# A change to a kernel

A Trainium2 kernel in raw Bass. Each change is traced through the code before it is run; then its result is given, and at the end why.

## The inputs

From the reference program:

~~~python
D_MODEL = 1024
BATCH = 1
SEQ = 256
DEPTH = 1
HEAD_DIM = 64
DIL_PAIRS = ((128, 1), (512, 4), (2048, 16))
DIL_HEADS_PER_GROUP = 4
DIL_HEADS = DIL_HEADS_PER_GROUP * len(DIL_PAIRS)
DIL_WIDTH = DIL_HEADS * HEAD_DIM
DIL_OUT_WIDTH = DIL_HEADS_PER_GROUP * HEAD_DIM
SWA_WINDOW = 128
SWA_Q_HEADS = 8
SWA_KV_HEADS = 2
SWA_Q_WIDTH = SWA_Q_HEADS * HEAD_DIM
SWA_KV_WIDTH = SWA_KV_HEADS * HEAD_DIM
ROPE_THETA = 500000.0
ROPE_DIM = HEAD_DIM // 4
D_FF = 4 * D_MODEL
BLOCK = 128
EPS = 1e-6
NEG = -1e30
IN_SIZES = (DIL_WIDTH, DIL_WIDTH, DIL_WIDTH, SWA_Q_WIDTH, SWA_KV_WIDTH, SWA_KV_WIDTH, D_MODEL, D_MODEL)
IN_WIDTH = sum(IN_SIZES)
DEPTH_2 = 2
MIX_WIDTH = D_MODEL
DIFF_WIDTH = MIX_WIDTH // 2
DIFF_HEADS = DIFF_WIDTH // (2 * HEAD_DIM)
SWA_WIDTH = MIX_WIDTH - DIFF_WIDTH
SWA_Q_HEADS_2 = SWA_WIDTH // HEAD_DIM
SWA_GROUP = SWA_Q_HEADS_2 // SWA_KV_HEADS
WINDOW = 128
D_FF_2 = ((8 * D_MODEL // 3 + 127) // 128) * 128
ROPE_THETA_2 = 10000.0
LN_EPS = 1e-5
def setup_inputs(seed=0):
    out = dict(first_inputs(seed))
    for name, value in second_inputs(seed + 1).items():
        if name != "x":
            out[name + "_2"] = value
    return out
def setup_inputs(seed=0):
    import zlib
    import numpy as np
    out = dict(_drawn_inputs(seed))
    spreads = {}
    factors = {'ln1_g': 8.0,
     'q_norm_a': 8.0,
     'k_norm_a': 8.0,
     'q_norm_b': 8.0,
     'k_norm_b': 8.0,
     'sinks': 64.0,
     'ln2_g': 9.488,
     'diff_lambda_2': 2.891,
     'diff_subln_g_2': 8.0,
     'swa_sink_2': 64.0}
    for name, (base, spread) in spreads.items():
        noise = np.random.default_rng([zlib.crc32(name.encode()), seed]).standard_normal(out[name].shape)
        drawn = base * np.exp(spread * noise) if base else spread * noise
        out[name] = __import__('jax').numpy.asarray(drawn.astype(out[name].dtype))
    for name, factor in factors.items():
        out[name] = (out[name] * factor).astype(out[name].dtype)
    return out
~~~

## The kernel

This version passes the check below. Parts that the changes do not touch are left out, as marked.

~~~python
import math
from contextlib import ExitStack
import numpy as np
import concourse.bass as bass
from concourse import mybir
P = 128
# ... lines 7 to 12 stand in the diff
DIL_W = 768
DIL_G, DIL_SLOTS = 3, 4
V1, QB1, KB1, VB1, QKV1 = 2 * DIL_W, 3 * DIL_W, 3 * DIL_W + 512, 3 * DIL_W + 640, 3 * DIL_W + 768
FF1 = 4 * DM
# ... lines 17 to 19 left out
LAYERS = 2
KV = 2
ALPHA = (2.0 * LAYERS) ** 0.25
EPS1, EPS2 = 1e-6, 1e-5
LAMBDA_INIT = [0.8 - 0.6 * math.exp(-0.3 * l) for l in range(LAYERS)]
# ... lines 25 to 34 left out
BW = 512
UB = 4 * BW
# ... lines 37 to 48 left out
FFN_S = FF2 // FFN_H
# ... lines 50 to 52 left out
U_MLP = U_WOUT1 + 4
# ... lines 54 to 57 left out
L_UNITS = L_FFN2 + 3 * FFN_S
U_ALL = U_LAYER + LAYERS * L_UNITS
UNITS = 16
XT1 = 3
# ... lines 62 to 64 left out
XT_BANKS, XT_BANKS_MIX = (4, 5, 6, 7), (6, 7, 2, 3)
# ... lines 66 to 72 left out
DIFF_SCORES = {9 + 2 * j: HALF + 2 * j for j in range(4)}
DIFF_TURNS = {13 + 2 * j: HALF + 2 * j for j in range(4)}
DIFF_OUTS = {15 + 2 * j: HALF + 2 * j for j in range(4)}
ATT_HI = {0: 6, 2: 7, 4: 8, 6: 9, 8: 10, 10: 11, 16: 12, 17: 13, 19: 14}
# ... lines 77 to 82 stand in the diff
def mlp_down(s):
    return U_MLP + (4 * s + 4 if s < MLP_S - 1 else 4 * s + 2)
def up_index(g):
    return g - 1 if g < MLP_S else g - 2 - (g - MLP_S) // FFN_S
# ... lines 87 to 94 left out
FIRST_RING, RING = (0, 1, 2, 3, 4), (2, 3, 5, 6, 0, 1)
SLOT_OF = [FIRST_RING[u % 5] if u < U_MLP else RING[(u - U_MLP) % 6] for u in range(U_ALL)]
def earlier(u):
    return max((v for v in range(u) if SLOT_OF[v] == SLOT_OF[u]), default=None)
# ... lines 99 to 109 left out
def build(nc, x, positions, ln1_g, w_in, q_norm_a, k_norm_a, q_norm_b, k_norm_b, sinks, w_branch_a,
# ... lines 111 to 125 left out
    out_r = out[0].rearrange("(t p) n -> p t n", p=P)
    ctx = ExitStack()
    with ctx:
# ... lines 129 to 132 left out
        def sem(name):
            return ctx.enter_context(nc.semaphore(name))
        KB = 1024
# ... lines 136 to 146 left out
        wlo = [sb(f"wlo{j}", [P, UB], F32R, at=a) for j, a in enumerate(raw_at)]
        whi = [sb(f"whi{j}", [P, UB], F32R, at=a) for j, a in enumerate(hi_at)]
        xres = sb("xres", [P, TT, DM], at=at_xres)
        xt_both = sb("xt_both", [P, 2, KD, TOK], F32R, at=at_xt)
        xt_hi, xt_lo = xt_both[:, 0], xt_both[:, 1]
        ht_hi = [sb(f"ht_hi{j}", [P, BW // P, TOK], F32R, at=a) for j, a in enumerate((at_ht, at_spare))]
        ht_lo = [sb(f"ht_lo{j}", [P, BW // P, TOK], F32R, at=a + 4 * KB) for j, a in enumerate((at_ht, at_spare))]
        ln_g = sb("ln_g", [P, DM], at=at_ln)
        ln_b = sb("ln_b", [P, DM], at=at_ln + 4 * KB)
# ... lines 156 to 167 left out
        squares = sb("squares", [P, TT, DM], at=at_att)
        cent = sb("cent", [P, TT, DM], at=at_att + 16 * KB)
# ... lines 170 to 185 left out
        def little(name, shape, dt=F32):
            at = where[0]
            where[0] += -(-math.prod(shape[1:]) * (2 if dt == BF16 else 4) // 32) * 32
            assert where[0] <= at_xres
            return sb(name, shape, dt, at)
        mask = little("mask", [P, 6, TOK], BF16)
        ident = little("ident", [P, P])
# ... lines 193 to 202 left out
        sinb = little("sinb", [P, TT, ROPES])
        half = little("half", [P, 24])
        ssum = little("ssum", [P, 24])
# ... lines 206 to 211 stand in the diff
        g_cols = little("g_cols", [P, KD])
        top = little("top", [P, 4, 2])
        ntop = little("ntop", [P, 4, 2])
        nsink = little("nsink", [P, 4, 2])
        scratch = little("scratch", [P, 1])
# ... lines 217 to 220 left out
        sink2 = little("sink2", [P, LAYERS, 8])
        neg_sink2 = little("neg_sink2", [P, LAYERS, 8])
        dlam = little("dlam", [P, LAYERS, 4, HD])
        dprod = little("dprod", [P, LAYERS, 2, HD])
        dsum = little("dsum", [P, LAYERS, 2])
        dexp = little("dexp", [P, LAYERS, 2])
        lam = little("lam", [P, LAYERS])
# ... lines 228 to 233 left out
        ps = ctx.enter_context(nc.psum_tensor("ps", [P, 8, BW], F32))
# ... lines 235 to 245 left out
        used = sem("used")
        x_loaded = [sem(f"x_loaded{t}") for t in range(TT)]
        const_loaded = sem("const_loaded")
        g_loaded = sem("g_loaded")
# ... lines 250 to 259 left out
        xt_src = sem("xt_src")
# ... lines 261 to 293 left out
        ht_hi_done = sem("ht_hi_done")
        ht_lo_done = sem("ht_lo_done")
        res_ready = sem("res_ready")
        mean_ready = sem("mean_ready")
# ... lines 298 to 303 stand in the diff
        def load(sp, u, dst, src):
            if EARLIER[u] is not None:
                sp.wait_ge(used, EARLIER[u] + 1)
            sp.dma_start(dst, src).then_inc(loaded[SLOT_OF[u]], 32)
        def rows_of(u, k=4):
            return raw[SLOT_OF[u]][:, :].rearrange("p (k n) -> p k n", k=k)
# ... lines 310 to 312 left out
        def load_rows(sp, u, src):
            load(sp, u, rows_of(u, 2), src)
        def load_columns(sp, u, w, col):
            load(sp, u, rows_of(u, KD), w[:, :, col:col + BW // 2])
        def load_ffn_in(sp, u, w, s):
# ... lines 318 to 321 left out
            for j in range(2):
                if EARLIER[u + j] is not None:
                    sp.wait_ge(used, EARLIER[u + j] + 1)
                for c in range(2):
                    sp.dma_start(rows_of(u + j)[:, :, c * FFN_H:(c + 1) * FFN_H],
                                 w[:, 4 * j:4 * j + 4, c * FF2 + s * FFN_H:c * FF2 + (s + 1) * FFN_H]
                                 ).then_inc(loaded[SLOT_OF[u + j]], 16)
        def load_branch_b(sp, u, j):
            if EARLIER[u] is not None:
                sp.wait_ge(used, EARLIER[u] + 1)
            for r in range(KV):
                sp.dma_start(rows_of(u, 2)[r * HD:(r + 1) * HD, :, :],
                             wb_r[r, :, 2 * j:2 * j + 2, :]).then_inc(loaded[SLOT_OF[u]], 16)
        def load_window_rows(sp, u, l, col):
            if EARLIER[u] is not None:
                sp.wait_ge(used, EARLIER[u] + 1)
            for r in range(KV):
                row = BW + r * 4 * HD
                sp.dma_start(rows_of(u)[r * HD:(r + 1) * HD, :, :],
                             w_out_2[l, row:row + 4 * HD, col:col + BW].rearrange("(g d) n -> d g n", d=HD)
                             ).then_inc(loaded[SLOT_OF[u]], 16)
        def load_ln(sp, n, l, j):
            if j == 1:
                sp.wait_ge(o_ready, UNITS * (l + 2))
            sp.wait_ge(xt_src, 4 * n + 4)
            sp.dma_start(ln_g[:, :], ln_g_2[l, j, :].partition_broadcast(P)).then_inc(g_loaded, 16)
            sp.dma_start(ln_b[:, :], ln_b_2[l, j, :].partition_broadcast(P)).then_inc(g_loaded, 16)
# ... lines 349 to 361 left out
        def _(sp):
            sp.dma_start(xres[:, 0, :], x_r[:, 0, :]).then_inc(x_loaded[0], 16)
            sp.dma_start(g_rows[:, :], ln1_g[0, :].rearrange("(k p) -> k p", p=P)).then_inc(g_rows_loaded, 16)
            for u in range(2):
                sp.dma_start(rows_of(u)[:, 0:2, :], w_in_r[:, 4 * u:4 * u + 2, 0:BW]).then_inc(half_loaded[u], 16)
                sp.dma_start(rows_of(u)[:, 2:4, :], w_in_r[:, 4 * u + 2:4 * u + 4, 0:BW]).then_inc(loaded[SLOT_OF[u]], 32)
            sp.dma_start(xres[:, 1, :], x_r[:, 1, :]).then_inc(x_loaded[1], 16)
# ... lines 369 to 375 left out
            sp.dma_start(ln_g[:, :], ln2_g[0, :].partition_broadcast(P)).then_inc(g_loaded, 16)
            for s in range(MLP_S):
                if s == 1:
                    sp.wait_ge(xt_src, 8)
# ... lines 380 to 389 left out
            for l in range(LAYERS):
                u, n = U_LAYER + L_UNITS * l, XT1 + 4 * l
# ... lines 392 to 396 left out
                load_strip(sp, u + L_PROJ + P_DV, w_in2_r[l], DV2)
                for h in range(2):
                    load_window_rows(sp, u + L_WOUT + h, l, h * BW)
# ... lines 400 to 411 stand in the diff
                cols, k = slice(b * BW, (b + 1) * BW), 4 * (u % 2) + b
                m = act.activation(whi[j][:, cols], raw[j][:, cols], ACT.Copy, scale=g_cols[:, k:k + 1])
            return m
        def scaled_lo(dve, u, blocks):
            j = SLOT_OF[u]
            for b in blocks:
                cols, k = slice(b * BW, (b + 1) * BW), 4 * (u % 2) + b
                m = dve.scalar_tensor_tensor(wlo[j][:, cols], raw[j][:, cols], g_cols[:, k:k + 1],
                                             whi[j][:, cols].bitcast(F32), ALU.mult, ALU.subtract)
            return m
        def half_split_hi(act, u, h):
            act.wait_ge(half_loaded[u] if h == 0 else loaded[SLOT_OF[u]], 16 if h == 0 else 32)
# ... lines 424 to 427 left out
        def split_hi(act, u):
# ... lines 429 to 433 left out
            act.activation(whi[j][:, :], raw[j][:, :], ACT.Copy).then_inc(hi_done, 1)
        def split_lo(dve, u):
# ... lines 436 to 440 left out
            dve.tensor_tensor(wlo[j][:, :], raw[j][:, :], whi[j][:, :].bitcast(F32), ALU.subtract).then_inc(lo_done, 1)
# ... lines 442 to 451 left out
        def rotate(eng, x1, x2, cos, sin, t1, t2, t3, t4):
# ... lines 453 to 456 left out
            eng.drain()
            eng.tensor_tensor(x1, t1, t2, ALU.subtract)
            return eng.tensor_tensor(x2, t3, t4, ALU.add)
        def rsqrt(pool, dst, src, scale, eps, done):
            pool.tensor_scalar(dst, src, scale, eps, ALU.mult, ALU.add)
            pool.drain()
            pool.tensor_tensor(dst, dst, half[:, 0:dst.shape[-1]], ALU.pow).then_inc(done, 1)
        def norm_pool(pool, q):
            for t in range(TT):
                pool.wait_ge(var_ready, 2 * q + t + 1)
                rsqrt(pool, lrs[:, t:t + 1], mv[:, t, 1:2], 1.0 / DM, EPS2 / ALPHA ** 2, lrs_ready)
        def rms_pool(pool, i):
            for t in range(TT):
                pool.wait_ge(rms_sum, 2 * i + t + 1)
                rsqrt(pool, lrs[:, t:t + 1], mv[:, t, 1:2], 1.0 / DM, EPS1, rms_rstd)
        @block.gpsimd
        def _(pool):
            pool.memset(ident[:, :], 0.0)
            pool.drain()
# ... lines 476 to 481 stand in the diff
                pool.dma_start(pos_i[:, 0, :], positions.rearrange("a (t p) -> p (a t)", p=P)).then_inc(const_loaded, 16)
                pool.dma_start(pos_i[:, 1, :], positions_2.rearrange("a (t p) -> p (a t)", p=P)).then_inc(const_loaded, 16)
            for j, g in enumerate((q_norm_a, k_norm_a, q_norm_b, k_norm_b)):
# ... lines 485 to 489 left out
            for j, f in enumerate(INV_FREQ):
# ... lines 491 to 493 left out
            pool.drain()
            rms_pool(pool, 0)
            pool.drain()
            pool.tensor_scalar(hrs[:, :], lrs[:, :], 0.5, None, ALU.mult).then_inc(half_rstd, 1)
# ... lines 498 to 504 left out
            pool.drain().then_inc(mask_pool, 1)
            for i, (heads, _) in enumerate(NORMS):
                pool.wait_ge(head_ss, i + 1)
                rsqrt(pool, rstd[:, 0:heads], ssum[:, 0:heads], 1.0 / HD, EPS1, head_rstd)
            for s in range(S1_GATES, S1):
                pool.wait_ge(proj_out, 2 * s + 2)
                g = gates[:, :, (s - S1_GATES) * BW:(s - S1_GATES + 1) * BW]
                pool.tensor_scalar(g, g, 0.5, 0.5, ALU.mult, ALU.add).then_inc(gate_half, 1)
            rms_pool(pool, 1)
            for l in range(LAYERS):
                q = 3 * l
                norm_pool(pool, q)
                for j in range(HALF):
# ... lines 518 to 524 stand in the diff
                for p in range(at, at + n):
                    if p % KD == KD - 1:
                        reads.setdefault(i + 1, []).append((S1_SOLID + p // (2 * KD), p // KD % 2))
                at += n
            assert at == 2 * KD * (S1 - S1_SOLID)
            return reads
        def xt_bank(banks, t, b, m):
            return ps[:, banks[2 * t + b], 0:m * P].rearrange("p (k n) -> p k n", k=m)
        def xt_act(act, n, tiles=KD, toks=range(TT), banks=XT_BANKS, halves=range(2)):
            for t in toks:
                for b in halves:
                    m = min(4, tiles - 4 * b)
                    act.wait_ge(xt_tr, 4 * n + 2 * t + b + 1)
                    act.activation(xt_hi[:, 4 * b:4 * b + m, t * P:(t + 1) * P], xt_bank(banks, t, b, m),
# ... lines 539 to 541 left out
        def read_strip(act, done, parts, banks, func, scale):
            act.wait_ge(used, done)
            for t in range(TT):
                for col, width, dst in parts:
                    src, d = ps[:, banks[t], col:col + width], dst(t)
                    if len(d.shape) == 3:
                        src = src.rearrange("p (g d) -> p g d", d=HD)
# ... lines 549 to 572 left out
        def read_gate_tile(act, s, t):
# ... lines 574 to 576 left out
            else:
                act.wait_ge(used, 2 * s + 2)
            act.activation(gates[:, t, c:c + BW], ps[:, t, :], ACT.Tanh, scale=hrs[:, t:t + 1]).then_inc(proj_out, 1)
# ... lines 580 to 595 left out
        def pair_place(a, u):
            h, t = unit1(u)
            tok = slice(t * P, (t + 1) * P)
# ... lines 599 to 603 left out
        def exps(act, u):
            act.wait_ge(top_ready, u + 1)
            i, e = u % 4, ebuf1[u % 3]
            if u < HALF:
                w = width_of(u)
                act.activation(e[:, 0:w], e[:, 0:w], ACT.Exp, bias=ntop[:, i, 0:1],
                               accum_out=den[:, i, 0:1]).then_inc(e_ready, 1)
                return
            w = width_of(u) // KV
            for r in range(KV):
                o = act.activation(e[:, r * w:(r + 1) * w], e[:, r * w:(r + 1) * w], ACT.Exp,
                                   bias=ntop[:, i, r:r + 1], accum_out=den[:, i, r:r + 1])
            o.then_inc(e_ready, 1)
            g = unit1(u)[0]
            for r in range(KV):
                o = act.activation(esink[:, i, r:r + 1], sink1[:, g + 4 * r:g + 4 * r + 1], ACT.Exp,
                                   bias=ntop[:, i, r:r + 1])
# ... lines 621 to 627 left out
        def pair_act(act, u):
            act.wait_ge(o_ready, u + 2)
            dst, src = pair_place(0, u)
            act.activation(dst, src, ACT.Copy).then_inc(pair_hi, 1)
# ... lines 632 to 644 left out
        def layer_exps(act, l, f):
            act.wait_ge(top_ready, UNITS * (l + 1) + f + 1)
            i, e = f % 4, ebuf_of(f)
            for r in range(KV):
                if f < HALF:
                    n, src = TOK + 1, e[:, r, 0:TOK + 1]
                else:
                    n, src = TOK, layer_set(f)[:, r, :]
# ... lines 653 to 667 left out
        def layer_out_act(act, l, f):
            act.wait_ge(o_ready, UNITS * (l + 1) + f - f % 2 + 2)
            act.activation(rope[:, f % 4, 0:2 * HD], out_place(f), ACT.Square,
                           accum_out=dss[:, f - HALF:f - HALF + 1]).then_inc(o_act, 1)
# ... lines 672 to 678 left out
        def read_diff_v(act, l, u, t):
            if t == 0:
                act.wait_ge(dv_tile, l + 1)
            else:
                act.wait_ge(used, u + L_PROJ + P_ALL)
# ... lines 684 to 688 left out
        def head_square(act, i):
# ... lines 690 to 692 left out
            act.drain()
            act.activation(square1[:, 0:heads * HD], proj1[:, i % 2, col:col + heads * HD], ACT.Square).then_inc(head_sq, 1)
        def rms_act(act, i, toks=range(TT)):
            for t in toks:
                if i > 0:
                    act.wait_ge(res_ready, t + 1)
                act.activation(normed[:, t, :], xres[:, t, :], ACT.Square,
                               accum_out=mv[:, t, 1:2]).then_inc(rms_sum, 1)
        def norm_act(act, q, t):
# ... lines 702 to 707 stand in the diff
                act.wait_ge(used, u + 1)
                act.activation(hid_a[:, t, 0:w], ps[:, t, 0:w], ACT.Silu if ffn else ACT.Relu).then_inc(hid_act, 1)
        def ht_act(act, g, ffn):
            k = (FFN_H if ffn else BW) // P
            for t in range(TT):
                act.wait_ge(hid_tr, hid_turns(g) + t + 1)
                act.activation(ht_hi[0][:, 0:k, t * P:(t + 1) * P],
# ... lines 715 to 719 left out
        def ffn_act(act, u, g, f, after):
            for j in range(2):
                split_hi(act, u + ffn_up(1) + j)
            act.activation(scratch[:, :], ident[:, 0:1], ACT.Silu)
# ... lines 724 to 726 left out
            for s in range(1, FFN_S - 1):
# ... lines 728 to 732 left out
                act.activation(ht_hi[s % 2][:, 0:2, :], hidden2, ACT.Copy).then_inc(ht_hi_done, 2)
# ... lines 734 to 738 left out
            for k in range(2):
                act.wait_ge(hid_ready, 2 * (g + e) + k + 1)
                act.activation(ht_hi[e % 2][:, k, :], hidden2[:, k, :], ACT.Copy).then_inc(ht_hi_done, 1)
        @block.scalar
        def _(act):
# ... lines 744 to 826 left out
            for l in range(LAYERS):
# ... lines 828 to 870 left out
                        split_hi(act, u + L_PROJ + ATT_HI[i])
                heads_act(act, n + 2, 1)
                for t in range(TT):
                    norm_act(act, 3 * l + 1, t)
# ... lines 875 to 883 stand in the diff
                for b in halves:
                    m = min(4, tiles - 4 * b)
                    ks, tok = slice(4 * b, 4 * b + m), slice(t * P, (t + 1) * P)
                    dve.wait_ge(xt_hi_done, 4 * n + 2 * t + b + 1)
                    dve.tensor_tensor(xt_lo[:, ks, tok], xt_bank(banks, t, b, m),
                                      xt_hi[:, ks, tok].bitcast(F32), ALU.subtract).then_inc(xt_lo_done, 1)
        def maxima(dve, u):
# ... lines 891 to 894 left out
            if u < HALF:
# ... lines 896 to 900 left out
                dve.drain()
# ... lines 902 to 909 left out
            dve.drain()
            dve.scalar_tensor_tensor(ntop[:, i, :], top[:, i, :], -1.0, nsink[:, i, :], ALU.mult, ALU.min).then_inc(top_ready, 1)
        def probs(dve, u):
            i, w, e = u % 4, width_of(u), ebuf1[u % 3]
            if u < HALF:
                dve.wait_ge(e_ready, u + 1)
                dve.reciprocal(rden[:, i, 0:1], den[:, i, 0:1])
                dve.drain()
# ... lines 918 to 921 left out
            dve.drain()
            dve.reciprocal(rden[:, i, :], den[:, i, :])
            dve.drain()
# ... lines 925 to 928 left out
        def pair_dve(dve, u):
            dve.wait_ge(pair_hi, u // 2 + 1)
            dst, src = pair_place(1, u)
            dve.tensor_tensor(dst, src, pair_place(0, u)[0].bitcast(F32), ALU.subtract).then_inc(o_out, 2)
        def rotate_out(dve, l, part, t, bank, ready):
# ... lines 934 to 938 left out
            dve.wait_ge(*ready)
            dve.drain()
            dve.tensor_tensor(t1.rearrange("p (h d) -> p h d", d=HD), x, c, ALU.mult)
            dve.tensor_tensor(t2.rearrange("p (h d) -> p h d", d=HD), x, s, ALU.mult).then_inc(rope_read, 1)
            dve.drain()
# ... lines 944 to 954 left out
        def rope_tables2(dve):
            for j, scale in enumerate((SCALE, 1.0)):
                for h in range(2):
                    cols = slice(h * ROPE2, (h + 1) * ROPE2)
# ... lines 959 to 961 left out
        def layer_max(dve, l, f):
# ... lines 963 to 965 left out
            if f < HALF:
# ... lines 967 to 972 left out
                dve.drain()
# ... lines 974 to 1003 left out
        def heads_dve(dve, n, t):
            tok = slice(t * P, (t + 1) * P)
# ... lines 1006 to 1008 left out
        def sum_squares(dve, i):
            heads = NORMS[i][0]
            dve.wait_ge(head_sq, i + 1)
            dve.tensor_reduce(ssum[:, 0:heads], square1[:, 0:heads * HD].rearrange("p (h d) -> p h d", d=HD),
                              AX.X, ALU.add).then_inc(head_ss, 1)
        def norm_heads(dve, i):
# ... lines 1015 to 1019 left out
            dve.drain()
# ... lines 1021 to 1026 left out
            dve.drain()
# ... lines 1028 to 1032 left out
        def rms_dve(dve, i, toks=range(TT)):
            dve.wait_ge(g_loaded, 16)
            for t in toks:
                dve.wait_ge(rms_rstd, 2 * i + t + 1)
                for h in range(2):
                    cols = slice(h * BW, (h + 1) * BW)
                    dve.scalar_tensor_tensor(normed[:, t, cols], xres[:, t, cols], lrs[:, t:t + 1], ln_g[:, cols],
                                             ALU.mult, ALU.mult).then_inc(xt_src, 1)
# ... lines 1041 to 1046 left out
        def ht_dve(dve, g, ffn):
            k = (FFN_H if ffn else BW) // P
            for t in range(TT):
                tok = slice(t * P, (t + 1) * P)
                dve.wait_ge(ht_hi_done, 2 * g + t + 1)
                dve.tensor_tensor(ht_lo[0][:, 0:k, tok], ps[:, HID_BANKS[t], 0:k * P].rearrange("p (k n) -> p k n", k=k),
                                  ht_hi[0][:, 0:k, tok].bitcast(F32), ALU.subtract).then_inc(ht_lo_done, 1)
# ... lines 1054 to 1061 left out
        def ffn_dve(dve, u, g, after):
# ... lines 1063 to 1067 left out
            for s in range(1, FFN_S - 1):
                split_lo(dve, u + ffn_up(s + 1))
                dve.wait_ge(used, u + ffn_up(s) + 1)
                up_sum(dve, 0, 0, 2).then_inc(up_read, 1)
                split_lo(dve, u + ffn_up(s + 1) + 1)
                dve.wait_ge(used, u + ffn_up(s) + 2)
                up_sum(dve, 1, 0, 2).then_inc(up_read, 1)
                dve.drain()
# ... lines 1076 to 1083 left out
            dve.wait_ge(used, u + ffn_up(e) + 1)
# ... lines 1085 to 1087 left out
            for k in range(2):
                cols = slice(k * TOK, (k + 1) * TOK)
                if k == 0:
                    dve.wait_ge(up_tile, g // FFN_S + 1)
                else:
                    dve.wait_ge(used, u + ffn_up(e) + 2)
                m = up_sum(dve, 1, k, 1)
                if k == 1:
                    m.then_inc(up_read, 1)
                dve.drain()
                dve.wait_ge(hid_act, hid_acts(g + e) + 2)
                dve.tensor_tensor(hid_b[:, 1, cols], hid_a[:, 1, cols], hid_b[:, 0, cols], ALU.mult).then_inc(hid_ready, 1)
# ... lines 1100 to 1106 stand in the diff
                    dve.wait_ge(used, u + 1)
                elif t == 1 and not ffn:
                    dve.wait_ge(used, u)
                else:
                    dve.wait_ge(y_done, y + 2 * t + h + 1)
                dve.scalar_tensor_tensor(xs, src, (0.5 if ffn else 1.0) / ALPHA, xs, ALU.mult, ALU.add,
                                         accum_out=sums[:, t, h:h + 1])
            def mean(t):
                dve.drain()
                dve.tensor_scalar(nmean[:, t:t + 1], sums[:, t, 0:1], sums[:, t, 1:2], -1.0 / DM,
                                  ALU.add, ALU.mult).then_inc(mean_ready, 1)
                dve.drain()
            def centre(t):
                dve.scalar_tensor_tensor(cent[:, t, :], xres[:, t, :], nmean[:, t:t + 1], ln_g[:, :], ALU.add, ALU.mult)
            def scale(t):
                dve.drain()
                dve.wait_ge(lrs_ready, 2 * q + t + 1)
                for h in range(2):
                    cols = slice(h * BW, (h + 1) * BW)
                    dve.scalar_tensor_tensor(xres[:, t, cols], cent[:, t, cols], lrs[:, t:t + 1], ln_b[:, cols],
                                             ALU.mult, ALU.add).then_inc(xt_src, 1)
            banks = XT_BANKS if ffn else XT_BANKS_MIX
            add(0, 0)
            add(0, 1)
            mean(0)
            dve.wait_ge(g_loaded, 16 + 32 * (q + 1))
            centre(0)
            scale(0)
# ... lines 1135 to 1148 stand in the diff
            dve.tensor_copy(pos_f[:, :, :], pos_i[:, :, :])
            dve.drain()
            for t in range(TT):
                for b, (a, z) in enumerate(((0, ROPE1), (ROPE1, ROPES))):
                    dve.tensor_scalar(ang[:, t, a:z], inv[:, a:z], pos_f[:, b, t:t + 1], None, ALU.mult)
            dve.drain()
            dve.tensor_scalar(turns[:, :, :], ang[:, :, :], 1.0 / (2 * math.pi), ROUND, ALU.mult, ALU.add)
            dve.drain()
            dve.tensor_scalar(turns[:, :, :], turns[:, :, :], ROUND, None, ALU.subtract)
            for c in TWO_PI:
                dve.drain()
                dve.scalar_tensor_tensor(ang[:, :, :], turns[:, :, :], -c, ang[:, :, :], ALU.mult, ALU.add)
            dve.drain()
            dve.tensor_scalar(ang[:, :, :], ang[:, :, :], PI_LOW, -PI_LOW, ALU.min, ALU.max)
            dve.drain()
            dve.scalar_tensor_tensor(part[:, :, :], ang[:, :, :], -1.0, ang[:, :, :], ALU.mult, ALU.min)
            dve.drain()
            dve.tensor_scalar(part[:, :, :], part[:, :, :], math.pi / 2, None, ALU.add).then_inc(ang_ready, 1)
        def stride_masks(dve):
            for b, bits in enumerate((3, 15)):
                dve.tensor_scalar(dist4[:, b, :], dist[:, :], bits, None, ALU.bitwise_and)
            dve.drain()
# ... lines 1171 to 1175 left out
        def lambdas_sums(dve):
            dve.tensor_tensor(dprod[:, :, :, :], dlam[:, :, 0:4:2, :], dlam[:, :, 1:4:2, :], ALU.mult)
            dve.drain()
            dve.tensor_reduce(dsum[:, :, :], dprod[:, :, :, :], AX.X, ALU.add).then_inc(lam_sum, 1)
        def lambdas(dve):
# ... lines 1181 to 1184 left out
            dve.drain()
            dve.tensor_copy(one_lam[:, :, 1:2], lam[:, :].unsqueeze(2))
        @block.vector
        def _(dve):
            dve.wait_ge(g_turned, 1)
            dve.tensor_copy(g_cols[:, :], ps[:, 0, 0:KD]).then_inc(g_ready, 1)
            dve.drain()
# ... lines 1192 to 1238 left out
            dve.drain().then_inc(xt_src, 4)
# ... lines 1240 to 1259 left out
            def add_branches(t, h, done):
                cols = slice(h * BW, (h + 1) * BW)
# ... lines 1262 to 1267 left out
            add_branches(0, 1, (y_done, 1)).then_inc(res_ready, 1)
            rms_dve(dve, 1, (0,))
            split_lo(dve, mlp_up(0) + 1)
            add_branches(1, 1, (used, U_WOUT1 + 4)).then_inc(res_ready, 1)
# ... lines 1272 to 1281 left out
            for s in range(1, MLP_S):
                for j in range(2):
                    if s < MLP_S - 1:
                        split_lo(dve, mlp_up(s + 1) + j)
                    dve.wait_ge(used, mlp_up(s) + j + 1)
                    up_sum(dve, j, 0, 2).then_inc(up_read, 1)
                    dve.drain()
# ... lines 1289 to 1295 left out
            for t in range(TT):
                for h in range(2):
                    cols = slice(h * BW, (h + 1) * BW)
                    if t == h == 1:
                        dve.wait_ge(used, U_LAYER)
                    else:
                        dve.wait_ge(y_done, 1 + 2 * t + h + 1)
                    dve.tensor_tensor(xres[:, t, cols], xres[:, t, cols], ps[:, 4 + 2 * t + h, :],
                                      ALU.add).then_inc(xt_src, 1)
            xt_dve(dve, XT1)
            for l in range(LAYERS):
                u, g, n, q = U_LAYER + L_UNITS * l, MLP_S + 2 * FFN_S * l, XT1 + 4 * l, 3 * l
                y, last = 4 + 8 * l, l == LAYERS - 1
# ... lines 1309 to 1345 left out
                            sub_norm(dve, l, DIFF_OUTS[i - 1] + j)
                    if i in ATT_LO and i != AHEAD and i not in DIFF_SCORES:
                        split_lo_half(dve, u + L_PROJ + ATT_LO[i][0], ATT_LO[i][1])
                split_lo_half(dve, u + L_FFN2 + 1, 1)
# ... lines 1350 to 1356 stand in the diff
            o, tok = ps[:, bank, 0:width], slice(t * P, (t + 1) * P)
            pe.matmul(o, hi[:, k, tok], block_of(whi, u, b, width), start=start, stop=False)
            pe.matmul(o, hi[:, k, tok], block_of(wlo, u, b, width), start=False, stop=False)
            return pe.matmul(o, lo[:, k, tok], block_of(whi, u, b, width), start=False, stop=stop)
        def strip_block(pe, u, k, banks, width=BW):
# ... lines 1362 to 1365 left out
            for t in range(TT):
                m = tile_mm(pe, xt_hi, xt_lo, k, v, b, t, banks[t], k == 0, k == KD - 1, width)
            if b == n - 1:
                m.then_inc(used, 1)
        def strip(pe, u, banks, width=BW, between=None, at=2):
# ... lines 1371 to 1376 left out
        def xt_half_pe(pe, n, t, b, src, tiles=KD, banks=XT_BANKS):
            if n == 0:
                pe.wait_ge(x_loaded[t], 16)
            else:
                pe.wait_ge(xt_src, 4 * n + 2 * t + b + 1)
# ... lines 1382 to 1384 left out
        def first_tile(pe, n, u, t, bank, before_last=None):
            o, tok = ps[:, bank, :], slice(t * P, (t + 1) * P)
# ... lines 1387 to 1393 left out
            for k in range(KD):
# ... lines 1395 to 1399 left out
                if t == TT - 1 and k % 4 == 3:
                    m.then_inc(used, 1)
            return m
        def pairs_of_first_tile(pe, q, what):
            o, tok, u = ps[:, 0, :], slice(0, P), q // 2
# ... lines 1405 to 1432 left out
        def first_strip(pe, n, src, u, turned=1, banks=XT_BANKS, tile=None):
# ... lines 1434 to 1619 left out
        def strip_piece(pe, l, u, p):
# ... lines 1621 to 1635 left out
            if t == 1 and k % 4 == 3:
                m.then_inc(used, 1)
            if t == 0 and k == KD - 1:
                m.then_inc(dv_tile if part == 2 else rope_tile, 1)
        def wout_piece(pe, l, v, h, k0, t, k, start):
# ... lines 1641 to 1649 left out
            if t == 1 and k == 3:
                m.then_inc(used, 1)
            return m
        def heads_pe(pe, n, t, l):
            pe.wait_ge(xt_src, 4 * n + 2 * t + 2)
# ... lines 1655 to 1676 left out
        def up_chunk(pe, u, g, first=None, tile=False):
            for j in range(2):
# ... lines 1679 to 1688 left out
                m.then_inc(used, 1)
        def down_tile(pe, u, k, h, t, first, last, kh, par):
            return tile_mm(pe, ht_hi[par], ht_lo[par], kh, u, 2 * k + h, t, 4 + 2 * t + h, first, last)
        def down(pe, units, g, par, first=False):
            pe.wait_ge(ht_lo_done, 2 * g + 2)
            for i, u in enumerate(units):
                pe.wait_ge(lo_done, u + 1)
                for k in range(2):
                    for h in range(2):
# ... lines 1698 to 1703 stand in the diff
            for s in range(1, e):
                up_chunk(pe, u + ffn_up(s), g + s, True if s == 1 else None)
                down(pe, (u + ffn_down(s - 1),), g + s - 1, 1 - s % 2, s == 1)
            par = e % 2
            up_chunk(pe, u + ffn_up(e), g + e, tile=True)
            before, end = u + ffn_down(e - 1), u + ffn_down(e)
            pe.wait_ge(lo_done, before + 1)
            pe.wait_ge(ht_lo_done, 2 * (g + e - 1) + 2)
            for t in range(TT):
                for k in range(2):
                    for h in range(2):
                        m = down_tile(pe, before, k, h, t, False, False, k, 1 - par)
                if t == 0:
                    pe.wait_ge(lo_done, end + 1)
                    pe.wait_ge(ht_lo_done, 2 * (g + e) + 2)
# ... lines 1719 to 1726 stand in the diff
        @block.tensor
        def _(pe):
            pe.wait_ge(ident_ready, 1)
            for _ in range(12):
                pe.transpose(ps[:, 3, 0:P], ident[:, :], ident[:, :])
            pe.wait_ge(g_rows_loaded, 16)
            pe.transpose(ps[:, 0, 0:KD], g_rows[:, :], ident[0:KD, 0:KD]).then_inc(g_turned, 1)
            for b in range(2):
                xt_half_pe(pe, 0, 0, b, xres)
            for _ in range(6):
                pe.transpose(ps[:, 3, 0:P], ident[:, :], ident[:, :])
# ... lines 1738 to 1773 left out
            for t in range(TT):
                pe.wait_ge(o_out, HALF + 4 * (t + 1))
                for j in range(2):
# ... lines 1777 to 1783 left out
                    if t == 1:
                        m.then_inc(used, 1)
# ... lines 1786 to 1799 left out
            for t in range(TT):
                pe.wait_ge(ht_lo_done, 2 * e + 2)
                for h in range(2):
                    for k in range(4):
# ... lines 1804 to 1806 left out
                        if t == h == 1 and k % 2 == 1:
                            m.then_inc(used, 1)
                    if t == 0 or h == 0:
                        m.then_inc(y_done, 1)
# ... lines 1811 to 1889 left out
~~~

## The check

Each version is built for the chip and then run in the instruction-level simulator with its race detector on. The run must end, and the outputs must be finite and agree with the reference within bounds. A version can fail by a data race, a semaphore race, a deadlock, NaN or inf, wrong values, a read of memory that it has not written, or a refusal by the build. The simulator fills memory that was never written with NaN and refuses most reads of bytes that still belong to an earlier tile. The race detector takes semaphore waits and drains, with what follows from them, as order. Queue order serves between TensorE's matmuls and transposes, except in the row-tile case below; on another engine it does not order a compute instruction's write after an earlier compute instruction's read, whatever the distance. It also counts as data races, when nothing orders them, two engines on one PSUM bank and 32-partition quadrant, reads included; two matmuls from different row tiles of one tiling mode into one bank and quadrant; and two Pool instructions in which different Q7 cores both read or both write the same 16 partitions, the cores being counted from each operand's start partition. A wait on an engine's compute instruction covers its earlier compute instructions. Most reads of SBUF or PSUM bytes last written under another tensor's name are refused, padding included.

## Change 1, to the kernel above

~~~diff
--- before.py
+++ after.py
@@ -7,6 +7,8 @@
 TOK = 256
 TT = TOK // P
 DM = 1024
+ROOT_DM = 32
+assert ROOT_DM ** 2 == DM
 KD = DM // P
 HD = 64
 N1 = 5120
@@ -77,6 +79,8 @@
 ATT_LO = {0: (6, 0), 1: (6, 1), 2: (7, 0), 3: (7, 1), 6: (8, 0), 7: (8, 1), 8: (9, 0), 11: (9, 1), 13: (10, 0), 15: (10, 1),
           16: (11, 0), 17: (11, 1), 18: (12, 0), 19: (12, 1), 20: (13, 0), 21: (13, 1), 24: (14, 0)}
 AHEAD = 6
+LAST_PIECES = ((0, slice(0, BW)), (0, slice(BW, DM)), (1, slice(0, BW)), (1, slice(BW, DM - BW // 2)),
+               (1, slice(DM - BW // 2, DM)))
 ATT_ROPES = {0: (P_DQ, 0), 2: (P_DQ, 1), 4: (P_DK, 0), 6: (P_DK, 1)}
 def mlp_up(s):
     return U_MLP + (4 * s - 2 if s else 0)
@@ -206,6 +210,9 @@
         rstd = little("rstd", [P, 24])
         sums = little("sums", [P, TT, 2])
         nmean = little("nmean", [P, TT])
+        nmean_root = little("nmean_root", [P, TT])
+        quarter = little("quarter", [P, 4])
+        eps2 = little("eps2", [P, 1])
         mv = little("mv", [P, TT, 2])
         lrs = little("lrs", [P, TT])
         hrs = little("hrs", [P, TT])
@@ -298,6 +305,8 @@
         var_ready = sem("var_ready")
         lrs_ready = sem("lrs_ready")
         stored = sem("stored")
+        last_quarter = sem("last_quarter")
+        rows_out = sem("rows_out")
         up_tile = sem("up_tile")
         up_read = sem("up_read")
         y_done = sem("y_done")
@@ -400,12 +409,10 @@
                 for h in range(2):
                     load(sp, u + L_WOUT + 2 + h, rows_of(u + L_WOUT + 2 + h), w_out2_r[l][:, 0:4, h * BW:(h + 1) * BW])
                 load_ffn(sp, u + L_FFN2, 1, l, n + 3)
-            for t in range(TT):
-                for h in range(2):
-                    cols = slice(h * BW, (h + 1) * BW)
-                    sp.wait_ge(xt_src, 4 * (XT1 + 4 * LAYERS) + 2 * t + h + 1)
-                    sp.dma_start(out_r[:, t, cols], xres[:, t, cols]).then_inc(stored, 16)
-            sp.wait_ge(stored, 32 * TT)
+            for i, (t, cols) in enumerate(LAST_PIECES):
+                sp.wait_ge(rows_out, i + 1)
+                sp.dma_start(out_r[:, t, cols], xres[:, t, cols]).then_inc(stored, 16)
+            sp.wait_ge(stored, 16 * len(LAST_PIECES))
         def scaled_hi(act, u, blocks):
             j = SLOT_OF[u]
             for b in blocks:
@@ -476,6 +483,7 @@
             pool.affine_select(out=ident[:, :], in_=ident[:, :], compare_op=ALU.not_equal, fill=1.0,
                                base=0, pattern=[[-1, P]], channel_multiplier=1).then_inc(ident_ready, 1)
             pool.memset(half[:, :], -0.5)
+            pool.memset(eps2[:, :], EPS2 / ALPHA ** 2)
             pool.memset(one_lam[:, :, :], 1.0)
             pool.wait_ge(hi_done, 2)
             with nc.allow_non_contiguous_dma(reason="positions, one to a partition"):
@@ -518,7 +526,8 @@
                     pool.wait_ge(o_act, UNITS * l + HALF + j + 1)
                     rsqrt(pool, drs[:, j:j + 1], dss[:, j:j + 1], 1.0 / (2 * HD), EPS2, drs_ready)
                 norm_pool(pool, q + 1)
-                norm_pool(pool, q + 2)
+                if l < LAYERS - 1:
+                    norm_pool(pool, q + 2)
         def gate_reads():
             reads, at = {}, 3 * QK1_FILL
             for i, n in enumerate(GATE_FILL):
@@ -702,6 +711,12 @@
             act.wait_ge(mean_ready, 2 * q + t + 1)
             act.activation(squares[:, t, :], xres[:, t, :], ACT.Square, bias=nmean[:, t:t + 1],
                            accum_out=mv[:, t, 1:2]).then_inc(var_ready, 1)
+        def last_norm_act(act, q, t):
+            act.wait_ge(mean_ready, 2 * q + t + 1)
+            act.activation(squares[:, t, :], xres[:, t, :], ACT.Square, bias=nmean_root[:, t:t + 1], scale=1.0 / ROOT_DM,
+                           accum_out=mv[:, t, 1:2])
+            act.drain()
+            act.activation(lrs[:, t:t + 1], mv[:, t, 1:2], ACT.Sqrt, bias=eps2[:, 0:1]).then_inc(var_ready, 1)
         def hidden_act(act, g, u, ffn):
             w = FFN_H if ffn else BW
             for t in range(TT):
@@ -875,9 +890,13 @@
                     xt_act(act, n + 3, toks=(t,), banks=XT_BANKS_MIX)
                 last = l == LAYERS - 1
                 ffn_act(act, u + L_FFN2, g + FFN_S, 2 * l + 1, () if last else (u + L_UNITS, u + L_UNITS + 1))
+                if last:
+                    act.activation(scratch[:, :], ident[:, 0:1], ACT.Sqrt)
                 for t in range(TT):
-                    norm_act(act, 3 * l + 2, t)
-                    if not last:
+                    if last:
+                        last_norm_act(act, 3 * l + 2, t)
+                    else:
+                        norm_act(act, 3 * l + 2, t)
                         xt_act(act, n + 4, toks=(t,))
         def xt_dve(dve, n, tiles=KD, toks=range(TT), banks=XT_BANKS, halves=range(2)):
             for t in toks:
@@ -1100,7 +1119,7 @@
                 ht_rest(dve, g + e, e % 2, k, 1, hidden2[:, k:k + 1, :], k + 1, 1)
             for v in after[1:]:
                 split_lo_half(dve, v, 1)
-        def norm_dve(dve, q, n, y, u, ffn, last=False):
+        def norm_dve(dve, q, n, y, u, ffn):
             def add(t, h):
                 xs, src = xres[:, t, h * BW:(h + 1) * BW], ps[:, 4 + 2 * t + h if ffn else 4 * h + t, :]
                 if t == h == 1:
@@ -1135,14 +1154,51 @@
             add(1, 0)
             add(1, 1)
             mean(1)
-            if not last:
-                xt_dve(dve, n, toks=(0,), banks=banks, halves=(0,))
+            xt_dve(dve, n, toks=(0,), banks=banks, halves=(0,))
             centre(1)
-            if not last:
-                xt_dve(dve, n, toks=(0,), banks=banks, halves=(1,))
+            xt_dve(dve, n, toks=(0,), banks=banks, halves=(1,))
             scale(1)
-            if not last:
-                xt_dve(dve, n, toks=(1,), banks=banks)
+            xt_dve(dve, n, toks=(1,), banks=banks)
+        def last_norm_dve(dve, q, y, u):
+            def add(t, a, z, total, *ready):
+                xs, src = xres[:, t, a:z], ps[:, 4 + 2 * t + a // BW, a % BW:a % BW + z - a]
+                dve.wait_ge(*ready)
+                dve.scalar_tensor_tensor(xs, src, 0.5 / ALPHA, xs, ALU.mult, ALU.add, accum_out=total)
+            def mean(t, first, second):
+                dve.drain()
+                dve.tensor_scalar(nmean_root[:, t:t + 1], first, second, -1.0 / (DM * ROOT_DM),
+                                  ALU.add, ALU.mult).then_inc(mean_ready, 1)
+                dve.tensor_scalar(nmean[:, t:t + 1], first, second, -1.0 / DM, ALU.add, ALU.mult)
+                dve.drain()
+            def centre(t):
+                dve.scalar_tensor_tensor(cent[:, t, :], xres[:, t, :], nmean[:, t:t + 1], ln_g[:, :], ALU.add, ALU.mult)
+            def factor(t):
+                dve.wait_ge(var_ready, 2 * q + t + 1)
+                m = dve.reciprocal(lrs[:, t:t + 1], lrs[:, t:t + 1])
+                dve.drain()
+                return m
+            def scale(t, cols):
+                dve.scalar_tensor_tensor(xres[:, t, cols], cent[:, t, cols], lrs[:, t:t + 1], ln_b[:, cols],
+                                         ALU.mult, ALU.add).then_inc(rows_out, 1)
+            add(0, 0, BW, sums[:, 0, 0:1], y_done, y + 1)
+            add(0, BW, DM, sums[:, 0, 1:2], y_done, y + 2)
+            mean(0, sums[:, 0, 0:1], sums[:, 0, 1:2])
+            dve.wait_ge(g_loaded, 16 + 32 * (q + 1))
+            centre(0)
+            factor(0)
+            for t, cols in LAST_PIECES[:2]:
+                scale(t, cols)
+            add(1, 0, BW, quarter[:, 0:1], y_done, y + 3)
+            add(1, BW, DM - BW // 2, quarter[:, 1:2], last_quarter, 1)
+            dve.drain()
+            dve.tensor_tensor(quarter[:, 2:3], quarter[:, 0:1], quarter[:, 1:2], ALU.add)
+            add(1, DM - BW // 2, DM, quarter[:, 3:4], used, u + 1)
+            mean(1, quarter[:, 2:3], quarter[:, 3:4])
+            centre(1)
+            dve.drain()
+            factor(1)
+            for i, (t, cols) in enumerate(LAST_PIECES[2:]):
+                scale(t, cols)
         def angles(dve):
             dve.wait_ge(consts_set, 1)
             dve.wait_ge(const_loaded, 16 * 10)
@@ -1350,7 +1406,10 @@
                 heads_dve(dve, n + 2, 1)
                 norm_dve(dve, q + 1, n + 3, y + 3, u + L_FFN2 - 1, False)
                 ffn_dve(dve, u + L_FFN2, g + FFN_S, () if last else (u + L_UNITS, u + L_UNITS + 1))
-                norm_dve(dve, q + 2, n + 4, y + 5, u + L_UNITS - 1, True, last)
+                if last:
+                    last_norm_dve(dve, q + 2, y + 5, u + L_UNITS - 1)
+                else:
+                    norm_dve(dve, q + 2, n + 4, y + 5, u + L_UNITS - 1, True)
         def block_of(w, u, b, width=BW):
             return w[SLOT_OF[u]][:, b * width:(b + 1) * width]
         def tile_mm(pe, hi, lo, k, u, b, t, bank, start, stop, width=BW):
@@ -1698,6 +1757,16 @@
                         for t in range(TT):
                             m = down_tile(pe, u, k, h, t, first and i == k == 0, False, 2 * i + k, par)
                 m.then_inc(used, 1)
+        def last_columns(pe, u, par):
+            for q in range(2):
+                o = ps[:, 7, q * BW // 2:(q + 1) * BW // 2]
+                for k in range(2):
+                    a, tok = (2 * k + 1) * BW + q * BW // 2, slice(P, TOK)
+                    hi, lo = (w[SLOT_OF[u]][:, a:a + BW // 2] for w in (whi, wlo))
+                    pe.matmul(o, ht_hi[par][:, k, tok], hi, start=False, stop=False)
+                    pe.matmul(o, ht_hi[par][:, k, tok], lo, start=False, stop=False)
+                    m = pe.matmul(o, ht_lo[par][:, k, tok], hi, start=False, stop=q == k == 1)
+                m.then_inc(last_quarter if q == 0 else used, 1)
         def ffn_pe(pe, u, g, f, n, late=None, banks=XT_BANKS):
             e = FFN_S - 1
             first_strip(pe, n, xres, u, banks=banks)
@@ -1719,8 +1788,11 @@
                 else:
                     m.then_inc(used, 1)
                 for h in range(2):
+                    if t == h == 1 and late is None:
+                        last_columns(pe, end, par)
+                        break
                     for k in range(2):
-                        if t == h == k == 1 and late is not None:
+                        if t == h == k == 1:
                             late()
                         m = down_tile(pe, end, k, h, t, False, k == 1, k, par)
                     m.then_inc(used if t == h == 1 else y_done, 1)
~~~

### Trace

1. Hunks in order.
   - Constants: `ROOT_DM = 32` is added, and `LAST_PIECES` lists five (t, columns) pieces.
   - SBUF: `nmean_root` [P,2], `quarter` [P,4] and `eps2` [P,1] are added through `little`.
   - Semaphores: `last_quarter` and `rows_out` are added.
   - SP: the final stores wait on `rows_out` instead of `xt_src`; the final `stored` wait becomes 16*5.
   - Pool: `memset(eps2)` is added, and the last `norm_pool(pool, q + 2)` is dropped for the last layer.
   - ACT: `last_norm_act` adds a scaled Square, a drain and a Sqrt into `lrs`, plus a warming Sqrt into `scratch`.
   - DVE: `norm_dve` loses `last`; `last_norm_dve` is added and chosen for the last layer.
   - PE: `last_columns` writes bank 7 in two column halves, and `ffn_pe` uses it when `late is None`.

2. Piece arithmetic. BW = 512 and DM = 1024, so `DM - BW // 2` = 768. The pieces are t=0: 0:512 and 512:1024, then t=1: 0:512, 512:768 and 768:1024. Together they cover both token tiles once. `scale` is called for `LAST_PIECES[:2]` and then `[2:]`, five increments of `rows_out` in list order. SP waits i+1 for piece i, so each store follows its own write. `stored` ends at 80, which matches `16 * len(LAST_PIECES)`.

3. Is the statistic right? The passing form sums (x - mean)^2 in `mv` and scales by 1/DM later. Here Square takes scale 1/32 and bias `nmean_root` = -(s0+s1)/(1024*32) = -mean/32, so the accumulator is sum((x-mean)^2)/1024, the variance. The Sqrt adds `eps2` = EPS2/ALPHA^2, the same epsilon as `norm_pool`, and `factor` takes a reciprocal. The Trainium skill's ScalarE page allows a [128,1] bias. The values hold.

4. Is the ACT accumulator read stale by the Sqrt? `act.drain()` stands between the Square and the Sqrt that reads `mv[:, t, 1:2]`. `var_ready` is on the Sqrt, and a wait on it covers the earlier Square. `factor` waits `2 * q + t + 1`, one increment per t as in `norm_act`. The count is unchanged.

5. Who writes `lrs` now? Pool no longer does for this last norm, because its call is guarded. ACT writes it after `mean_ready`, which DVE posts long after its previous reads of `lrs` for the middle norm. DVE then rewrites it in place and drains before `scale`. Ordered.

6. `nmean` and `nmean_root`: `mean` drains, writes `nmean_root` with the increment, then writes `nmean`, then drains before `centre` reads `nmean`. ACT reads only `nmean_root`, whose own instruction carries the increment. `scale(0)` overwrites `xres` after `centre(0)` has read it, with the drain in `factor` between them, and after ACT's Square via `var_ready`. `eps2` is set early on Pool, ahead of `pool.drain().then_inc(mask_pool, 1)`; later ACT work depends on Pool output through many chains. That closes as far as the print goes.

7. `quarter`: `add(1, 0, BW)` writes column 0, the next add writes column 1, and `dve.drain()` precedes the tensor_tensor into column 2. The third add writes column 3, and `mean(1, ...)` drains before reading 2 and 3. Every column is written before it is read.

8. `last_columns`, by hand. With q=0, o = `ps[:, 7, 0:256]`. For k=0, a = (1)*512+0 = 512; for k=1, a = 3*512 = 1536. These match blocks 2k+h with h=1, so the weights are right. Six matmuls run, and the sixth posts `last_quarter`. With q=1, o = `ps[:, 7, 256:512]`, with a = 768 and 1792; six more matmuls run, and the last posts `used`. All use `start=False`, so sums already in the bank continue. The halves stay within the 2048-column strip. Accumulation is correct.

9. Who reads bank 7, and when? `add(1, BW, DM - BW // 2, quarter[:, 1:2], last_quarter, 1)` gives t=1, a=512, z=768. The bank is 4 + 2*1 + 512//512 = 7, and the columns are 512 % 512 = 0 to 256. Its only wait for the PE is `dve.wait_ge(last_quarter, 1)`, on top of the earlier `y_done, y + 3` for bank 6.

10. Does anything hold the PE back after `last_quarter`? Between `m.then_inc(last_quarter ...)` for q=0 and the first `pe.matmul` for q=1 there is no wait; the loop runs straight on. Thus the q=1 matmuls write `ps[:, 7, 256:512]`, partitions 0 to 127, while nothing orders them against the DVE read of `ps[:, 7, 0:256]`, partitions 0 to 127. The columns are disjoint, but the bank and all four quadrants are the same.

11. Could another wait order the read after q=1? The wait `used, u + 1` comes only at the following add, two instructions after the drain. Earlier DVE instructions depend on `y_done` values that the PE posts before `last_columns`, on `g_loaded`, and on `var_ready` for t=0, none of which derives from the q=1 matmuls. The reverse order would need the PE to wait for the DVE read, and no PE wait stands between the two halves. The pair is therefore unordered.

12. The Trainium skill's PSUM page says a TensorE write and a VectorE read on one bank and quadrant collide even on disjoint columns, and advises guarding by bank times quadrant rather than by address. The check counts the same pair as a data race, reads included. The finding follows from the ordering itself rather than from timing.

13. Remaining places. `add(1, 0, BW)` reads bank 6 after `y_done, y + 3`, posted after the h=0 loop; the PE then works on bank 7 only, so that is clean. Banks 4 and 5 were finished at t=0. `late is None` selects the new path; the callers of `ffn_pe` are left out. If another call lacked `late`, the same two-half pattern would occur there too, which does not remove the finding. No deadlock appears: each awaited semaphore has a producer that does not wait on anything its consumer does after that wait. The operands are legal, since a single PSUM input enters each DVE add.

14. Weighing. Arithmetic, counts and SBUF ordering all hold. The split of bank 7 lets the DVE read its first half while the PE may still write its second, with no order either way. A race detector that goes by bank and quadrant should report this, ahead of any value comparison. The forecast is a data race on PSUM bank 7.

Verdict before the run: it fails with a data race (chance of passing: 4 in 100).

### Result

The version failed with a data race.

~~~text
PsumBankConflict: PSUM bank conflict (core 0): DVE READ(ps) and the earlier PE WRITE(ps) both use PSUM bank 7, partitions 0-31, and nothing orders them: the earlier instruction is PE instruction #6719 and engine DVE is only synchronized with PE instructions through #6713.
Prior Instruction I-11895 :  PE Matmult out=[dt.float32@ps_set+3840:[[4096, 128], [1, 256]]] in=[dt.float32r@whi6_69_set+1792:[[2048, 128], [1, 256]], dt.float32r@ht_lo0_74_set+384:[[1024, 128], [1, 128]]] start_tensor_calc=False stop_tensor_calc=True tile_size=(128, 128) tile_position=(0, 0)  update:S[used]++1
Current Instruction I-4298 : DVE TensorScalarPtr wait:S[last_quarter]>=1 out=[dt.float32@xres_70_set+1536:[[2048, 128], [1, 256]], dt.float32@quarter_129_set+1:[[4, 128], [1, 1]]] in=[dt.float32@ps_set+3584:[[4096, 128], [1, 256]], 0.35355339059327373, dt.float32@xres_70_set+1536:[[2048, 128], [1, 256]]] op0=AluOpType.mult reverse0=False op1=AluOpType.add reverse1=False apply_transpose=False is_tensor_scalar_addr=False is_scalar_tensor_tensor=True is_tensor_tensor_scan=False negate_second_output=False 
~~~

## Trying a fix

Steps 9 to 12 found it. The message's PE write at `ps_set+3840` is the q=1 half, `ps[:, 7, 256:512]`, instruction #6719; the DVE read at `ps_set+3584` waits only for `last_quarter`, reached at #6713. Both use bank 7, and the message names partitions 0-31.

~~~diff
--- before.py
+++ after.py
@@ -1191,7 +1191,11 @@
             add(1, 0, BW, quarter[:, 0:1], y_done, y + 3)
             add(1, BW, DM - BW // 2, quarter[:, 1:2], last_quarter, 1)
+            tail = xres[:, 1, DM - BW // 2:DM]
+            dve.scalar_tensor_tensor(tail, ps[:, 7, BW // 2:BW], 0.5 / ALPHA, tail, ALU.mult, ALU.add)
             dve.drain()
             dve.tensor_tensor(quarter[:, 2:3], quarter[:, 0:1], quarter[:, 1:2], ALU.add)
-            add(1, DM - BW // 2, DM, quarter[:, 3:4], used, u + 1)
+            dve.wait_ge(used, u + 1)
+            dve.scalar_tensor_tensor(tail, ps[:, 0, 0:BW // 2], 0.5 / ALPHA, tail, ALU.mult, ALU.add,
+                                     accum_out=quarter[:, 3:4])
             mean(1, quarter[:, 2:3], quarter[:, 3:4])
             centre(1)
@@ -1759,12 +1763,13 @@
                 m.then_inc(used, 1)
         def last_columns(pe, u, par):
-            for q in range(2):
-                o = ps[:, 7, q * BW // 2:(q + 1) * BW // 2]
-                for k in range(2):
-                    a, tok = (2 * k + 1) * BW + q * BW // 2, slice(P, TOK)
-                    hi, lo = (w[SLOT_OF[u]][:, a:a + BW // 2] for w in (whi, wlo))
-                    pe.matmul(o, ht_hi[par][:, k, tok], hi, start=False, stop=False)
-                    pe.matmul(o, ht_hi[par][:, k, tok], lo, start=False, stop=False)
-                    m = pe.matmul(o, ht_lo[par][:, k, tok], hi, start=False, stop=q == k == 1)
+            for q, bank in enumerate((7, 0)):
+                o = ps[:, bank, 0:BW // 2]
+                a, tok = 3 * BW + q * BW // 2, slice(P, TOK)
+                hi, lo = (w[SLOT_OF[u]][:, a:a + BW // 2] for w in (whi, wlo))
+                pe.matmul(o, ht_hi[par][:, 1, tok], hi, start=q == 1, stop=False)
+                pe.matmul(o, ht_hi[par][:, 1, tok], lo, start=False, stop=False)
+                m = pe.matmul(o, ht_lo[par][:, 1, tok], hi, start=False, stop=q == 1)
+                if q == 0:
+                    m = down_tile(pe, u, 0, 1, 1, False, True, 0, par)
                 m.then_inc(last_quarter if q == 0 else used, 1)
         def ffn_pe(pe, u, g, f, n, late=None, banks=XT_BANKS):
~~~

After `last_quarter` the PE writes only bank 0, while the DVE reads bank 7. The last three products enter bank 0 and are added to `tail` after a drain, so sums and semaphore counts stay the same. Bank 0 is likely free: the PE has waited for `ht_lo_done`, which should follow the last readers of the hidden banks. The left-out bank map and callers of `ffn_pe` are the main risk, a second hidden fault the lesser one. Chance of passing: 86 in 100.

The patched version passed the check.

The run confirms that the bank 7 conflict is gone and, in the simulator, that bank 0 was free, a guess at left-out lines; the patched version was not run on a chip. It cures the fault and keeps the split. The split is smaller than in change 1: `last_quarter` now also follows the `k=0` products of columns 256 to 511, and three half-width matmuls are left after it instead of six. "Sums and semaphore counts stay the same" holds for counts; sums are regrouped and may round differently.

## Why change 1 failed

VectorE may not read a PSUM bank while TensorE may still write the same bank and quadrant, even in other columns. The check states that rule, and the Trainium skill's PSUM page gives it for the chip.

In the starting kernel `norm_dve` read bank 7 under `if t == h == 1:` with `dve.wait_ge(used, u + 1)`, after all writes.

On a chip, accesses that overlap would do harm: the page measured `PSUM_COLLISION` and wrong read data on disjoint columns.

The trace in hindsight. The forecast was right. Steps 9 to 11 decided it, and they hold: the read waits for `last_quarter`, and nothing holds the PE back before `q=1`. Step 8's offsets 768 and 1792 recount correctly.

Step 6 on `eps2` rests on left-out lines ("as far as the print goes"), and step 13 leaves the callers of `ffn_pe` open. The patched version's pass supports the `LAST_PIECES` counts, the variance arithmetic and the `eps2` ordering in the simulator, since it keeps those lines; it does not settle them on a chip. The trace named no second fault, and the run showed none.

To carry over. When a change lets VectorE read part of a PSUM bank early, check whether TensorE still writes other columns of that bank in the same quadrants, and make the read wait for the last such write, make the remaining writes wait for the read, or move those writes to another bank whose earlier accesses are ordered before them.
